# A change to a kernel

A Trainium2 kernel in raw Bass. Each change is traced through the code before it is run; then its result is given, and at the end why.

## The inputs

From the reference program:

~~~python
D_MODEL = 1024
BATCH = 1
SEQ = 256
DEPTH = 2
D_MIX = D_MODEL
MLA_HEADS = 8
NOPE_DIM = 64
ROPE_DIM = 32
V_DIM = 64
QK_DIM = NOPE_DIM + ROPE_DIM
Q_RANK = 256
KV_RANK = 128
MLA_WIDTH = MLA_HEADS * V_DIM
LRU_WIDTH = D_MIX - MLA_WIDTH
LRU_BLOCKS = 8
LRU_BLOCK = LRU_WIDTH // LRU_BLOCKS
CONV_WIDTH = 4
LRU_C = 8.0
IN_SPLITS = (Q_RANK, Q_RANK + KV_RANK, Q_RANK + KV_RANK + ROPE_DIM,
             Q_RANK + KV_RANK + ROPE_DIM + LRU_WIDTH)
IN_COLS = Q_RANK + KV_RANK + ROPE_DIM + 2 * LRU_WIDTH
D_FF = 2816
N_EXPERTS = 8
TOP_K = 2
D_FF_EXPERT = 3584
N_DENSE = (DEPTH + 1) // 2
N_MOE = DEPTH // 2
ROPE_THETA = 10000.0
Q_BLOCK = 128
EPS = 1e-6
kernel_name = "hymba_mla_rglru_moe_adaln_trunk"
~~~

The reference program's inputs, by name, type and shape:

~~~text
x: float32 [1, 256, 1024]
c: float32 [1, 1024]
positions: int32 [1, 256]
w_ada: float32 [2, 2, 1024, 3072]
b_ada: float32 [2, 2, 3072]
norm_gain: float32 [2, 2, 1024]
w_in: float32 [2, 1024, 1440]
latent_gain: float32 [2, 384]
w_q_up: float32 [2, 256, 768]
w_kv_up: float32 [2, 128, 1024]
q_gain: float32 [2, 96]
k_gain: float32 [2, 96]
conv_w: float32 [2, 4, 512]
conv_b: float32 [2, 512]
w_a: float32 [2, 8, 64, 64]
b_a: float32 [2, 512]
w_x: float32 [2, 8, 64, 64]
b_x: float32 [2, 512]
lru_lambda: float32 [2, 512]
out_gain: float32 [2, 1024]
w_out: float32 [2, 1024, 1024]
ffn_w_gate: float32 [1, 1024, 2816]
ffn_w_up: float32 [1, 1024, 2816]
ffn_w_down: float32 [1, 2816, 1024]
router_w: float32 [1, 1024, 8]
moe_w_gate: float32 [1, 8, 1024, 3584]
moe_w_up: float32 [1, 8, 1024, 3584]
moe_w_down: float32 [1, 8, 3584, 1024]
~~~

## The kernel

This version passes the check below. Parts that the changes do not touch are left out, as marked.

~~~python
from contextlib import ExitStack
import numpy as np
import concourse.bass as bass
from concourse import mybir
from concourse.alu_op_type import AluOpType as ALU
F32 = mybir.dt.float32
F32R = mybir.dt.float32r
I32 = mybir.dt.int32
U32 = mybir.dt.uint32
ACT = mybir.ActivationFunctionType
AX = mybir.AxisListType.X
P = 128
# ... lines 13 to 19 left out
SPLITS = 3
# ... lines 21 to 25 left out
def trunk(nc, x_in, c_in, pos_in, w_ada, b_ada, norm_gain, w_in, latent_gain, w_q_up, w_kv_up, q_gain, k_gain,
          conv_w, conv_b, w_a, b_a, w_x, b_x, lru_lambda, out_gain, w_out, ffn_gate, ffn_up, ffn_down,
          router_w, moe_gate, moe_up, moe_down, out):
    _, SEQ, D = x_in.shape
# ... lines 30 to 38 left out
    HALF = ROPE // 2
# ... lines 40 to 43 left out
    NE = router_w.shape[2]
    D_FFE = moe_gate.shape[3]
    LAT = Q_RANK + KV_RANK + ROPE
    NT = SEQ // P
    KD = D // P
    LT = LRU // P
# ... lines 50 to 57 left out
    with ExitStack() as ctx:
        def sb(name, cols, dt=F32):
            return ctx.enter_context(nc.sbuf_tensor(name, [P, cols], dt))
# ... lines 61 to 65 left out
        def sem(name):
            if name not in sems:
                sems[name] = ctx.enter_context(nc.semaphore(name))
            return sems[name]
        ps = ctx.enter_context(nc.psum_tensor("ps", [P, 8, 512], F32))
        PIECE = KD * EW
        HALFP = PIECE // 2
        arena = sb("arena", SLOTS * PIECE)
        CELL = 3 * D
        CELLS = SLOTS * PIECE // CELL
# ... lines 76 to 79 left out
        F, Fr = two_views("F", 3724)
        ident = sb("ident", P)
# ... lines 82 to 84 left out
        ones = sb("ones", P)
        zero = sb("zero", 2)
        iota = sb("iota", SEQ + 1)
        colA = sb("colA", 126)
        colB = sb("colB", 96)
        adav = sb("adav", 4 * 24)[:, :].rearrange("p (a n) -> p a n", a=4)
# ... lines 91 to 94 left out
        st = sb("st", 48)
        rs = sb("rs", 48)
        mx = sb("mx", 2 * H)
        den = sb("den", 2 * H)
        mark = sb("mark", 16)
# ... lines 100 to 105 stand in the diff
        tokens, tokensr = two_views("tokens", 3 * D)
        def part(buf, at, *dims):
            n = int(np.prod(dims))
            v = buf[:, at:at + n]
            if len(dims) == 1:
                return v
            names = "abcd"[:len(dims)]
            return v.rearrange(f"p ({' '.join(names)}) -> p {' '.join(names)}",
                               **{k: d for k, d in zip(names[1:], dims[1:])})
        xn = part(F, 0, NT, D)
# ... lines 116 to 128 left out
        wbd = part(work, 2560, 2, LT, P)
# ... lines 130 to 161 left out
        hnat = part(F, 0, NT, D)
        e_tg = part(F, 2048, EW)
        e_hid = part(F, 2560, EW)
        fTs_last = part(Fr, 2048, 2, EFT * P)
        sel = part(F, 3072, NT, P)
        swTr = part(Fr, 3328, NT * P)
# ... lines 168 to 175 stand in the diff
        gacc = lq.rearrange("p i n -> p (i n)")
        ynat = hT[:, 0:KD // 2, :].rearrange("p k n -> p (k n)")
        moe_gate_acc = part(tokens, 2 * D, D)
        moe_gate_bias = tokens[0:1, 0:D]
        gate_row = hT[:, KD // 2:KD, :].rearrange("p k n -> p (k n)")
# ... lines 181 to 186 left out
        SPLIT0, TOKENS = CELLS, CELLS + 2 * SPLITS * HALFP // CELL
        def place(cell, cols):
            if cell < CELLS:
                return arena[:, cell * CELL:cell * CELL + cols]
            if cell < TOKENS:
                return split[:, (cell - SPLIT0) * CELL:(cell - SPLIT0) * CELL + cols]
            return tokens[:, 0:cols]
# ... lines 194 to 198 left out
        fills = [("ada", 0, k, c, []) for k, c in enumerate(SS0)]
        fills += [("win", 0, 0, SPLIT0, [])]
        fills += [("gate", 0, i, None, []) for i in range(7)]
        fills += [("win", 0, 1, SPLIT0 + 1, [])]
        fills += [("ada", 1, 0, TOKENS, [("ada_row", 4)]), ("ada", 1, 1, 0, [])]
# ... lines 204 to 214 stand in the diff
        STEPS = [("gate", 0, k) for k in range(KD)] + [("ada", 1, k) for k in range(KD)]
        STEPS += [("gate", 1, k) for k in range(KD)] + [("ada", 2, k) for k in range(KD)]
        STEPS += [("ada", 3, k) for k in range(KD)]
        step = {name: n + 1 for n, name in enumerate(STEPS)}
# ... lines 219 to 248 left out
        pieces = [("g", 0), ("u", 0)]
# ... lines 250 to 259 left out
        for kind, a, i, cell, _ in fills:
# ... lines 261 to 263 left out
        for kind, a, i, cell, _ in late:
# ... lines 265 to 273 left out
            eng.wait_ge(late_sem(cell) if (kind, a) == ("ada", 2) else fill_sem(cell), value)
# ... lines 275 to 285 left out
        def gate_piece(a, i):
            k0, n, cell, at = GATE[a][i]
            return (part(place(cell, CELL)[:, at:at + n * D], 0, n, D),
                    w_ada[0, a, k0 * P:(k0 + n) * P, 2 * D:].rearrange("(k p) n -> p k n", p=P))
        def unit(kind, c):
            at = (WORK0 + 2 * (c % 3)) * CELL + "gud".index(kind) * HALFP
            return arena[:, at:at + HALFP]
        TABLE = 2 * NE + 1
        COUNT = 2 * TABLE
# ... lines 295 to 299 left out
        def piece_half(j):
            j = j % HP
            at = piece_slot(j // 2) * PIECE + (j % 2) * HALFP
            return arena[:, at:at + HALFP]
        def bank2(b, n=2):
            return ps[:, b:b + n, :].rearrange("p b n -> p (b n)")
# ... lines 306 to 311 stand in the diff
        rec_ms = (7, 16)
        block = ctx.enter_context(nc.Block())
        @block.sync
        def _(sp):
            sp.dma_start(x[:, :, :], x_in[0].rearrange("(t p) d -> p t d", p=P)).then_inc(sem("x_in"), 16)
            def piece(i, e):
                kind, c = pieces[i]
                at = piece_slot(i) * PIECE
# ... lines 320 to 323 left out
                else:
                    w = moe_gate if kind == "g" else moe_up
                    src = w[0, es, :, c * EW:(c + 1) * EW].rearrange("e (k p) f -> p (e k) f", p=P)
# ... lines 327 to 333 stand in the diff
                if kind == "moe":
# ... lines 335 to 344 left out
                if kind == "ada":
                    w = ada_cols(a)
                    sp.dma_start(place(cell, w), w_ada[a // 2, a % 2, i * P:(i + 1) * P, 0:w]).then_inc(s, 16)
# ... lines 348 to 377 left out
            sp.wait_ge(sem("meta"), 1)
            passes = sp.value_load(meta[0:1, COUNT:COUNT + 1], min_val=NE, max_val=2 * NE)
# ... lines 380 to 390 left out
        def _(pool):
            g = nc.gpsimd
            g.memset(ident[:, :], 0.0).then_inc(sem("g0"), 1)
            g.memset(ones[:, :], 1.0).then_inc(sem("g0"), 1)
# ... lines 395 to 402 left out
            g.affine_select(out=ident[:, :], in_=ident[:, :], compare_op=ALU.not_equal, fill=1.0, base=0,
                            pattern=[[-1, P]], channel_multiplier=1).then_inc(sem("consts"), 1)
            g.affine_select(out=tri, in_=tri, compare_op=ALU.is_gt, fill=0.0, base=0,
                            pattern=[[1, P]], channel_multiplier=-1).then_inc(sem("consts"), 1)
            g.affine_select(out=mask, in_=mask, compare_op=ALU.is_ge, fill=NEG, base=0,
                            pattern=[[-1, P]], channel_multiplier=1).then_inc(sem("consts"), 1)
            g.iota(iota[:, :], pattern=[[1, SEQ + 1]], base=0, channel_multiplier=0,
                   allow_small_or_imprecise_dtypes=True).then_inc(sem("consts"), 1)
            for l in range(DEPTH):
                if l:
                    pool.wait_ge(sem("ada_step"), step["ada", 3, 1])
                    pool.wait_ge(sem("xT_ps"), tile_count(2, 1))
                else:
# ... lines 416 to 426 stand in the diff
                        for name, value in waits:
# ... lines 428 to 432 left out
                        if kind == "bias":
                            g.dma_start(ffn_gate_bias, b_ada[0, 1, 2 * D:].unsqueeze(0))\
                                .then_inc(sem("late_bias_in"), 16)
# ... lines 436 to 438 left out
            pool.wait_ge(sem("ada_red"), 4)
            g.dma_start(moe_gate_bias, b_ada[1, 1, 2 * D:].unsqueeze(0)).then_inc(sem("late_bias_in"), 16)
# ... lines 441 to 448 stand in the diff
            tr = nc.tensor.transpose
            def ada_rows(k):
                w = place(wait_fill(pe, "ada", 0, k), 2 * D)
# ... lines 452 to 454 left out
                last.then_inc(sem("ada_row"), 1)
# ... lines 456 to 459 left out
            def ada_columns(acc, js, bank, last_step):
                pe.wait_ge(sem("ada_step"), last_step)
# ... lines 462 to 465 left out
            def ada_reduce(acc, n, bank, last_step):
                ada_columns(acc, range(n), bank, last_step).then_inc(sem("ada_red"), 1)
            def norm_transposes():
                for t in range(NT):
                    pe.wait_ge(sem("xn"), t + 1)
# ... lines 471 to 479 left out
                pe.wait_ge(sem("xn"), 2 * n + t + 1)
# ... lines 481 to 487 left out
            def mixer(l):
# ... lines 489 to 497 left out
                    row_columns(rowbuf, 6).then_inc(sem("ada_red"), 1)
# ... lines 499 to 502 left out
                    pe.wait_ge(sem("x_new"), 2 * NT)
# ... lines 504 to 534 left out
                        last.then_inc(sem("rec_ps"), 1)
# ... lines 536 to 546 left out
                        pe.wait_ge(sem("ada_step"), step["gate", 0, KD - 1])
                        gate_row_sums(gacc, 2)
                last.then_inc(sem("rec_ps"), 1)
# ... lines 550 to 586 left out
                for half in range(2):
                    mm(ps[:, 4 + half, :].rearrange("p (h n) -> p h n", h=4), identr[:, :], four, start=True, stop=False,
                       skip_group_check=True)
                    for h in range(4 * half, 4 * half + 4):
                        last = mm(ps[:, 4 + half, (h % 4) * P:(h % 4 + 1) * P], qT[0:QK, h, 0:P], kT[0:QK, h, 0:P],
# ... lines 592 to 598 stand in the diff
                for b in range(4):
                    bank = (6, 7, 0, 1)[b]
                    mm(ps[:, bank, :].rearrange("p (h n) -> p h n", h=2)[:, :, P:2 * P], identr[:, :], two,
                       start=True, stop=False, skip_group_check=True)
                    for h in (2 * b, 2 * b + 1):
                        last = mm(ps[:, bank, (h % 2) * SEQ:(h % 2 + 1) * SEQ], qT[0:QK, h, P:2 * P], kT[0:QK, h, :],
                                  start=False, stop=True, skip_group_check=True)
# ... lines 606 to 612 stand in the diff
                    last = tr(ps[:, 4 + h // 4, (h % 4) * P:(h % 4 + 1) * P], s0[:, h, :], ident[:, :])
                last.then_inc(sem("pT_ps"), 1)
# ... lines 615 to 644 left out
                parts = [part(place(wait_fill(pe, "wout", l, i), 3 * D), 0, 3, D) for i in range(3)]
# ... lines 646 to 663 left out
                for t in range(NT):
                    for half in range(2):
                        if t == 1 and half == 1:
                            pe.wait_ge(sem("ms"), rec_ms[l])
# ... lines 668 to 673 stand in the diff
                    mm(out_, h, xh, start=first, stop=False, skip_group_check=True)
                    mm(out_, h, xl, start=False, stop=False, skip_group_check=True)
                    return mm(out_, lo, xh, start=False, stop=last_, skip_group_check=True)
# ... lines 677 to 711 left out
            def experts():
                def logits(t):
# ... lines 714 to 716 left out
                    last.then_inc(sem("lg_ps"), 1)
                tile_transposes(3, 0)
                for i in range(SPLITS):
                    mm(ps[:, 0, 0:1], ident[:, :], zero[:, 0:1], start=True, stop=True).then_inc(sem("w_used"), 1)
# ... lines 721 to 733 left out
                pe.wait_ge(sem("chosen"), 1)
                both = rs[:, 0:NT * NE]
                first = rs[:, 0:NE].unsqueeze(1).broadcast_to([P, 2, NE])
                mm(ps[:, 2, 0:2 * NE], tri, both, start=True, stop=False, skip_group_check=True)
# ... lines 738 to 749 stand in the diff
                last_spread(passes)
            def gather(p):
                pe.wait_ge(sem("sel"), p + 1)
                for k in range(KD):
                    for t in range(NT):
                        last = mm(ps[:, 2 + k // 4, (k % 4) * P:(k % 4 + 1) * P], hnat[:, t, k * P:(k + 1) * P],
# ... lines 756 to 766 stand in the diff
                pe.wait_ge(sem("yl"), p + 1)
                pe.wait_ge(sem("hT_lo"), 2 * p + 2)
# ... lines 769 to 783 left out
            def one_pass(p):
# ... lines 785 to 790 left out
                for j in range(HP):
# ... lines 792 to 812 left out
                            last = triple(ps[:, 2 * (c % 2) + (kind == "u"), :], hTh[:, kk, :], hTl[:, kk, :],
                                          (j % SPLITS, k * EW), EW, kk == 0, kk == KD - 1)
# ... lines 815 to 827 stand in the diff
                    if j == SWT_AFTER:
# ... lines 829 to 833 left out
            tr(ps[:, 0, P:P + 96], rowsB[0:96, :], ident[0:96, 0:96]).then_inc(sem("cols_ps"), 1)
# ... lines 835 to 842 left out
        def _(act):
# ... lines 844 to 852 left out
            for at, v in ((CB, conv_b), (BA, b_a), (BX, b_x), (LM, lru_lambda)):
                act.dma_start(r[at:at + 8, :], v.rearrange("l (j p) -> (l j) p", p=P)).then_inc(s, 16)
# ... lines 855 to 858 left out
            for l in range(DEPTH):
                for i, v in enumerate((q_gain, k_gain)):
# ... lines 861 to 881 stand in the diff
                for j in range(KD // 2):
                    last = A(hT[:, j, t * P:(t + 1) * P], ps[:, tile_bank(n, t), j * P:(j + 1) * P], ACT.Identity,
                             bias=adav[:, n, j:j + 1], scale=adaA[:, n, j:j + 1])
# ... lines 885 to 899 stand in the diff
                act.wait_ge(sem("ada_row"), KD)
                A(rowbuf, ps[:, 7, :], ACT.Copy).then_inc(sem("row_sb"), 1)
                act.wait_ge(sem("xT_ps"), 1)
                act.wait_ge(sem("mod"), 1)
# ... lines 904 to 907 left out
            def mixer(l):
                norm(2 * l)
                for t in range(NT):
                    act.wait_ge(sem("cn"), 2 * l + t + 1)
                    for i, (a, b) in enumerate(((0, Q_RANK), (Q_RANK, RAW), (RAW, LAT))):
                        last = A(sq[:, t, a:b], cn[:, t, a:b], ACT.Square, scale=float((b - a) ** -0.5),
# ... lines 914 to 920 stand in the diff
                for i in range(LT):
# ... lines 922 to 924 left out
                act.wait_ge(sem("rec_ps"), 2 * l + 2)
                A(gr, bank2(0).rearrange("p (i n) -> p i n", i=LT), ACT.Copy).then_inc(sem("rec_sb"), 1)
                act.wait_ge(sem("rec_sb"), l + 1)
                A(lq, gr, ACT.Square).then_inc(sem("g_sq"), 1)
                def squares(t):
# ... lines 930 to 939 left out
                    A(v_sb[:, t, :].rearrange("p (h n) -> p h n", h=H), kv[:, :, NOPE:NOPE + V], ACT.Copy,
                      scale=rs[:, 33 + 3 * t:34 + 3 * t]).then_inc(sem("v"), 1)
# ... lines 942 to 960 left out
                def exps(n, buf, b0, keys, at, heads):
                    act.wait_ge(sem("nmax"), 3 * l + n + 1)
                    per = 512 // keys
                    for h in heads:
                        src = ps[:, b0 + (h - heads[0]) // per, (h % per) * keys:(h % per + 1) * keys]
                        last = A(buf[:, h, :], src, ACT.Exp, bias=mx[:, at + h:at + h + 1], scale=SCALE,
                                 accum_out=den[:, at + h:at + h + 1])
# ... lines 968 to 994 left out
                for t in range(NT):
                    A(part(work, (11776, 12288)[t], H * V), osb[:, t, :, :].rearrange("p h n -> p (h n)"), ACT.Square,
                      accum_out=st[:, t:t + 1]).then_inc(sem("ss_o"), 1)
# ... lines 998 to 1009 left out
                else:
                    act.wait_ge(sem("piece0_in"), 16)
                    act.wait_ge(sem("wout_done"), 12)
                    A(wh[:, 0, :], piece_half(0), ACT.Copy).then_inc(sem("w_hi"), 1)
            def dense():
                def high(n):
# ... lines 1016 to 1019 left out
                    A(wh[:, n % SPLITS, :], unit(kind, c), ACT.Copy).then_inc(sem("f_hi"), 1)
                sum_squares(1)
                for t in range(NT):
                    evacuate_tile(1, t)
                    for half, ready in enumerate(("hT_act", "hT_dve")):
                        act.wait_ge(sem(ready), tile_count(1, t))
                        A(hh[:, 4 * half:4 * half + 4, t * P:(t + 1) * P], hT[:, 4 * half:4 * half + 4, t * P:(t + 1) * P],
                          ACT.Copy).then_inc(sem("hh"), 1)
                high(1)
                high(2)
                for n, (kind, c) in enumerate(units):
                    if kind == "u":
                        act.wait_ge(sem("f_wused"), n + 1)
                        A(f_tg, ps[:, 2 * (c % 2), :], ACT.Tanh, scale=0.5).then_inc(sem("f_tanh"), 1)
                        act.wait_ge(sem("f_hid"), c + 1)
                        A(fh[:, c % 2, :], f_hid, ACT.Copy).then_inc(sem("fh"), 1)
# ... lines 1036 to 1042 stand in the diff
                for t in range(NT):
                    act.wait_ge(sem("hnat_ps"), t + 1)
# ... lines 1045 to 1051 stand in the diff
                act.wait_ge(sem("meta"), 1)
                passes = act.value_load(meta[0:1, COUNT:COUNT + 1], min_val=NE, max_val=2 * NE)
                with act.Fori(0, passes) as p:
                    one_pass(p)
            def high(p, j):
# ... lines 1057 to 1060 left out
                A(wh[:, j % SPLITS, :], piece_half(j), ACT.Copy).then_inc(sem("w_hi"), 1)
            def high_h(p):
                for half in range(2):
                    act.wait_ge(sem("gath_ps"), 2 * p + half + 1)
                    A(hTh[:, half * 4:half * 4 + 4, :].rearrange("p k n -> p (k n)"), ps[:, 2 + half, :], ACT.Copy)\
                        .then_inc(sem("hT_hi"), 1)
            def one_pass(p):
                for j in range(HP):
                    if j == 0:
                        act.wait_ge(sem("y_sb"), p + 1)
                        A(yh, ynat, ACT.Copy).then_inc(sem("yh"), 1)
# ... lines 1072 to 1094 left out
        def _(dve):
            v = nc.vector
            chain = [0]
            def link(ins):
                chain[0] += 1
                ins.then_inc(sem("dve"), 1)
                dve.wait_ge(sem("dve"), chain[0])
            roots = [0]
            def steps(kind, a, ks):
                for k in ks:
                    n = step[kind, a, k]
                    if kind == "ada":
                        w = place(wait_fill(dve, "ada", a, k), ada_cols(a))
                        acc = place((0, TOKENS, 0, TOKENS)[a], ada_cols(a))
                    else:
                        if a == 0:
                            dve.wait_ge(sem("gate_in"), 16 * len(GATE[0]))
                        else:
                            dve.wait_ge(sem("late_gate_in"), 16 * len(GATE[1]))
                        k0, _, cell, at = [g for g in GATE[a] if g[0] <= k][-1]
                        w = place(cell, CELL)[:, at + (k - k0) * D:at + (k - k0 + 1) * D]
                        acc = gacc
                    if k == 0:
                        ins = v.tensor_scalar(acc, w, cact[:, 0:1], None, ALU.mult)
                    else:
                        ins = v.scalar_tensor_tensor(out=acc, in0=w, scalar=cact[:, k:k + 1], in1=acc, op0=ALU.mult,
                                                     op1=ALU.add)
                    ins.then_inc(sem("ada_step"), 1)
                    dve.wait_ge(sem("ada_step"), n)
            def rstd(n, inv, at=0, src=None):
                roots[0] += 1
                v.tensor_scalar(st[:, at:at + n], st[:, at:at + n] if src is None else src, inv, EPS, ALU.mult, ALU.add)\
                    .then_inc(sem("ms"), 1)
                dve.wait_ge(sem("root"), roots[0])
                link(v.reciprocal(rs[:, at:at + n], rs[:, at:at + n]))
            def normalise(n, t):
                dve.wait_ge(sem("ss_n"), 2 * n + t + 1)
                rstd(1, 1.0 / D, t)
                if n == 0:
                    dve.wait_ge(sem("x_in"), 16)
                v.tensor_scalar(xn[:, t, :], x[:, t, :], rs[:, t:t + 1], None, ALU.mult).then_inc(sem("xn"), 1)
# ... lines 1136 to 1139 left out
            v.tensor_copy(colB[:, :], ps[:, 0, P:P + 96]).then_inc(sem("cols_in"), 1)
# ... lines 1141 to 1146 left out
            v.tensor_copy(mark[:, 4:5], cact[:, 0:1]).then_inc(sem("setup"), 1)
            dve.wait_ge(sem("g0"), 5)
            v.tensor_copy(cpad[:, :, 31], cact[:, :]).then_inc(sem("cpad"), 1)
# ... lines 1150 to 1156 stand in the diff
                    link(v.reciprocal(z, z))
                    link(v.tensor_tensor(z, z, m2ls[:, :], ALU.mult))
# ... lines 1159 to 1167 left out
                if i == 1:
# ... lines 1169 to 1186 left out
                    v.tensor_copy(mark[:, 5:6], cact[:, 0:1]).then_inc(sem("ang"), 1)
                if i == 2:
                    dve.wait_ge(sem("a_set"), 4)
                    v.tensor_copy(mark[:, 6:7], cact[:, 0:1]).then_inc(sem("setup"), 1)
# ... lines 1191 to 1193 left out
            def modulation(a):
                dve.wait_ge(sem("ada_red"), (1, 2, 3, 4)[a])
                n = 2 * KD
                if a == 0:
                    link(v.tensor_tensor(adav[:, 0, 0:16].rearrange("p (r i) -> p r i", r=4),
# ... lines 1199 to 1205 stand in the diff
            def gate_broadcast(a, bank):
                dve.wait_ge(sem("grow_ps"), a + 1)
                dve.wait_ge(sem("bias_in"), 16 * (a // 2 + 1))
                v.tensor_tensor(gate_home(a), bank2(bank), gate_home(a), ALU.add).then_inc(sem("gate_ok"), 1)
            def norm(n):
# ... lines 1211 to 1216 left out
                dve.wait_ge(sem("mod"), 1)
# ... lines 1218 to 1221 left out
            def evacuate_tile(n, t):
                dve.wait_ge(sem("xT_ps"), tile_count(n, t))
                dve.wait_ge(sem("mod"), n + 1)
                for j in range(KD // 2, KD):
                    last = v.tensor_scalar(hT[:, j, t * P:(t + 1) * P],
                                           ps[:, tile_bank(n, t) + 1, (j - 4) * P:(j - 3) * P],
                                           adaA[:, n, j:j + 1], adav[:, n, j:j + 1], ALU.mult, ALU.add)
                last.then_inc(sem("hT_dve"), 1)
# ... lines 1230 to 1238 left out
                    ins.then_inc(sem("x_new"), 1)
# ... lines 1240 to 1243 left out
            def rope_tables(l):
                for i in range(2):
                    g1, g2 = (gains[:, 2 * l + i:2 * l + i + 1, a:a + HALF].broadcast_to([P, NT, HALF])
# ... lines 1247 to 1258 left out
            def mixer(l):
# ... lines 1260 to 1262 left out
                rope_tables(l)
                if l == 0:
# ... lines 1265 to 1271 stand in the diff
                for t in range(NT):
                    dve.wait_ge(sem("lat_ps"), 2 * l + t + 1)
# ... lines 1274 to 1282 left out
                v.tensor_scalar(st[:, 40:46], lat, EPS, None, ALU.add).then_inc(sem("ms"), 1)
                dve.wait_ge(sem("root"), roots[0])
                v.reciprocal(rs[:, 32:38], rs[:, 40:46]).then_inc(sem("rl"), 1)
# ... lines 1286 to 1306 left out
                def heads(t):
# ... lines 1308 to 1325 left out
                    last.then_inc(sem("ms"), 1)
                    roots[0] += 1
                    dve.wait_ge(sem("root"), roots[0])
# ... lines 1329 to 1344 left out
                dve.wait_ge(sem("qkT_ps"), 4 * l + 4)
# ... lines 1346 to 1352 stand in the diff
                v.tensor_copy(PT[:, 0, :, :].rearrange("p h n -> p (h n)"), bank2(4)).then_inc(sem("pT_d"), 1)
# ... lines 1354 to 1393 left out
                def update(t, half, n, scale):
# ... lines 1395 to 1400 left out
                    if n and half:
                        ins.then_inc(sem("x_new"), 1)
# ... lines 1403 to 1405 left out
                rstd(NT, 1.0 / (H * V))
# ... lines 1407 to 1412 stand in the diff
                        .then_inc(sem("gate_ok"), 1)
# ... lines 1414 to 1423 left out
                update(0, 1, 1, rs[:, 4:5])
# ... lines 1425 to 1431 stand in the diff
                    dve.wait_ge(sem("f_hi"), n + 1)
                    v.tensor_tensor(wl[:, n % SPLITS, :], unit(*units[n]), wh[:, n % SPLITS, :].bitcast(F32),
                                    ALU.subtract).then_inc(sem("f_lo"), 1)
                def low_tokens(t):
                    ts = slice(t * P, (t + 1) * P)
                    for half in range(2):
                        hs = slice(4 * half, 4 * half + 4)
# ... lines 1439 to 1444 stand in the diff
                low(1)
                low(2)
                for n, (kind, c) in enumerate(units):
# ... lines 1448 to 1461 left out
                    if kind == "u" and c == 2:
                        steps("gate", 1, (6,))
                        dve.wait_ge(sem("late_bias_in"), 16)
                        v.tensor_tensor(gacc[0:1, :], gacc[0:1, :], ffn_gate_bias, ALU.add).then_inc(sem("gate_ok"), 1)
                        dve.wait_ge(sem("gate_ok"), 2)
                        steps("gate", 1, (7,))
# ... lines 1468 to 1474 stand in the diff
                normalise(2, 0)
                down_update(1, 1)
                normalise(2, 1)
            def experts():
# ... lines 1479 to 1483 left out
                for t in range(NT):
                    dve.wait_ge(sem("lg_ps"), t + 1)
# ... lines 1486 to 1490 left out
                link(v.tensor_tensor(one.rearrange("p t r e -> p (t r) e"),
                                     iota[:, 0:NE].unsqueeze(1).broadcast_to([P, 2 * NT, NE]),
                                     idf.rearrange("p t r -> p (t r)").unsqueeze(2).broadcast_to([P, 2 * NT, NE]),
                                     ALU.is_equal))
                chosen = rs[:, 0:NT * NE]
# ... lines 1496 to 1503 stand in the diff
                per = part(F, 2724, NE)
                inc = part(F, 2716, NE)
                v.tensor_scalar(per, ps[:, 2, 2 * NE:3 * NE], float(P), 1.0, ALU.is_gt, ALU.add)
                for t in range(NT):
                    last = v.tensor_scalar(sel[:, t, :], iota[:, 1:P + 1], posm[:, t, 0:1], None, ALU.is_equal)
                last.then_inc(sem("sel"), 1)
                dve.wait_ge(sem("sel"), 1)
# ... lines 1511 to 1528 left out
                link(v.tensor_scalar(st[:, 10:12], st[:, 8:10], 0.5, 0.5, ALU.mult, ALU.add))
                link(v.tensor_scalar(st[:, 8:10], st[:, 8:10], -0.5, 0.5, ALU.mult, ALU.add))
                for r, w in ((0, st[:, 8:10]), (1, st[:, 10:12])):
# ... lines 1532 to 1538 stand in the diff
                passes = dve.value_load(meta[0:1, COUNT:COUNT + 1], min_val=NE, max_val=2 * NE)
                with dve.Fori(0, passes) as p:
# ... lines 1541 to 1558 left out
            def select(p):
                e = dve.value_load(meta[0:1, bass.ds(p, 1)], min_val=0, max_val=NE - 1)
                second = dve.value_load(meta[0:1, bass.ds(p + TABLE, 1)], min_val=0, max_val=1)
# ... lines 1562 to 1568 stand in the diff
            def one_pass(p):
                for j in range(HP):
# ... lines 1571 to 1587 left out
                    if j in turn_after:
                        c = turn_after[j]
                        dve.wait_ge(sem("fT_hi"), p * ECHUNKS + c + 1)
# ... lines 1591 to 1596 stand in the diff
                        dve.wait_ge(sem("w_used"), (p + 1) * HP + SPLITS)
                        dve.wait_ge(sem("swT"), p + 1)
                        v.scalar_tensor_tensor(out=ynat, in0=bank2(4), scalar=w_slot, in1=gate_row, op0=ALU.mult,
# ... lines 1600 to 1624 left out
~~~

## The check

Each version is built for the chip and then run in the instruction-level simulator with its race detector on. The run must end, and the outputs must be finite and agree with the reference within bounds. A version can fail by a data race, a semaphore race, a deadlock, NaN or inf, wrong values, a read of memory that it has not written, or a refusal by the build. The simulator fills memory that was never written with NaN and refuses most reads of bytes that still belong to an earlier tile. The race detector takes semaphore waits and drains, with what follows from them, as order. Queue order serves between TensorE's matmuls and transposes, except in the row-tile case below; on another engine it does not order a compute instruction's write after an earlier compute instruction's read, whatever the distance. It also counts as data races, when nothing orders them, two engines on one PSUM bank and 32-partition quadrant, reads included; two matmuls from different row tiles of one tiling mode into one bank and quadrant; and two Pool instructions in which different Q7 cores both read or both write the same 16 partitions, the cores being counted from each operand's start partition. A wait on an engine's compute instruction covers its earlier compute instructions. Most reads of SBUF or PSUM bytes last written under another tensor's name are refused, padding included.

## Change 1, to the kernel above

~~~diff
--- before.py
+++ after.py
@@ -100,6 +100,8 @@
         posm = sb("posm", NT * NE)[:, :].rearrange("p (t e) -> p t e", t=NT)
         wts = sb("wts", NT * NE)[:, :].rearrange("p (t e) -> p t e", t=NT)
         meta = sb("meta", 2 * (2 * NE + 1) + 1, I32)
+        slot_row = sb("slot_row", 1, U32)
+        h_rows = nc.dram_tensor("h_rows", (SEQ, D), F32, kind="Internal").ap()
         split, splitr = two_views("split", 2 * SPLITS * HALFP)
         wh = splitr[:, 0:SPLITS * HALFP].rearrange("p (s n) -> p s n", s=SPLITS)
         wl = splitr[:, SPLITS * HALFP:].rearrange("p (s n) -> p s n", s=SPLITS)
@@ -168,8 +170,9 @@
         swT = swTr.bitcast(F32)
         yh = part(tokensr, 2 * KD * P, D)
         yl = part(Fr, 2048, D)
-        w_tok = rs[:, 32:34]
-        w_slot = rs[:, 34:35]
+        w_row = rs[:, 32:36].rearrange("p (t c) -> p t c", t=NT)
+        w_slot = rs[:, 36:37]
+        hrow = part(F, 0, D)
         rowbuf = part(work, 12800, 512)
         cpad = part(work, 17728, KD, 63)
         pick = part(work, 18232, 8)
@@ -204,11 +207,13 @@
         fills += [("win", 0, 2, SPLIT0 + 2, [])]
         fills += [("ada", 1, 2, 1, []), ("ada", 1, 3, 2, [])]
         fills += [("win", 0, 3, SPLIT0 + 3, [])]
+        fills += [("ada", 1, 4, 5, [("ada_row", 6)])]
         fills += [("bias", 0, 0, None, [])]
-        fills += [("ada", 1, 4, 5, [("ada_row", 6)]), ("ada", 1, 5, 6, []), ("ada", 1, 6, 8, [("ada_row", 8)]),
-                  ("ada", 1, 7, 7, [("ada_red", 1)])]
+        fills += [("ada", 1, 5, 6, [])]
         fills += [("small", 0, 0, None, [("wbd_zero", 1)])]
-        fills += [("wout", 0, i, SPLIT0 + (0, 1, 3)[i], [("rec_ps", 2)] if i == 0 else []) for i in range(3)]
+        fills += [("ada", 1, 6, TOKENS - 1, [("rec_ps", 2)])]
+        fills += [("ada", 1, 7, 0, [("ada_step", 8 + 2)])]
+        fills += [("wout", 0, i, SPLIT0 + (0, 1, 3)[i], [("ada_step", 8 + 7)] if i == 2 else []) for i in range(3)]
         GATE = (((0, 1, 1, 2 * D), (1, 1, 2, 2 * D), (2, 1, TOKENS, 2 * D), (3, 1, 5, 2 * D), (4, 1, 6, 2 * D),
                  (5, 1, 7, 2 * D), (6, 2, 4, 512)),
                 ((0, 3, 1, 0), (3, 3, 2, 0), (6, 2, 0, 0)))
@@ -306,6 +311,7 @@
         up_done = {c: 2 * pieces.index(("u", c)) + 1 for c in range(ECHUNKS)}
         turn_after = {up_done[c] + (2 if c < ECHUNKS - 1 else 1): c for c in range(ECHUNKS)}
         GATHER_AFTER = up_done[ECHUNKS - 1]
+        ROWS_AFTER = 2 * pieces.index(("d", 3))
         SWT_AFTER = SPLIT_H_AFTER = GATHER_AFTER + 2
         assert (ECHUNKS - 1) % 2 == 0
         silu_after = {j: c for c, j in up_done.items()}
@@ -327,7 +333,7 @@
                     dst = part(arena, at, KD, EW)
                 sp.dma_start(dst, src).then_inc(sem(f"piece{piece_slot(i)}_in"), 16)
             for n, (kind, a, i, cell, waits) in enumerate(fills):
-                if n == 1:
+                if n == 3:
                     sp.wait_ge(sem("rowsA_in"), 16 * 12)
                 for name, value in waits:
                     sp.wait_ge(sem(name), value)
@@ -416,11 +422,10 @@
                     pool.wait_ge(sem("cols_in"), 1)
                     pool.wait_ge(sem("xT_ps"), 1)
                     pool.wait_ge(sem("setup"), 2)
-                g.memset(wbd[:, 0, :, :], 0.0).then_inc(sem("g2"), 1)
-                g.memset(wbd[:, 1, :, :], 0.0).then_inc(sem("g2"), 1)
+                g.memset(wbd[:, 0, :, :], 0.0).then_inc(sem("pad"), 1)
+                g.memset(wbd[:, 1, :, :], 0.0).then_inc(sem("pad"), 1)
                 g.memset(xp[:, :, 0:TAPS - 1], 0.0).then_inc(sem("pad"), 1)
-                pool.wait_ge(sem("g2"), 2 * (l + 1))
-                pool.wait_ge(sem("pad"), l + 1)
+                pool.wait_ge(sem("pad"), 3 * (l + 1))
                 g.memset(mark[:, 0:1], 0.0).then_inc(sem("wbd_zero"), 1)
                 if l == 0:
                     for kind, a, k, cell, waits in late:
@@ -441,8 +446,20 @@
             pool.wait_ge(sem("hnat_ps"), 2)
             g.memset(swT, 0.0).then_inc(sem("no_outputs"), 1)
             g.memset(ynat, 0.0).then_inc(sem("no_outputs"), 1)
-            pool.wait_ge(sem("no_outputs"), 2)
+            g.iota(w_row[:, :, 1:2], pattern=[[P, NT], [1, 1]], base=0, channel_multiplier=1,
+                   allow_small_or_imprecise_dtypes=True).then_inc(sem("no_outputs"), 1)
+            pool.wait_ge(sem("no_outputs"), 3)
             g.memset(mark[:, 3:4], 0.0).then_inc(sem("y_sb"), 1)
+            pool.wait_ge(sem("hnat"), 2)
+            g.dma_start(h_rows.rearrange("(t p) d -> p t d", p=P), hnat).then_inc(sem("late_bias_in"), 16)
+            pool.wait_ge(sem("meta"), 1)
+            pool.wait_ge(sem("late_bias_in"), 48)
+            passes = pool.value_load(meta[0:1, COUNT:COUNT + 1], min_val=NE, max_val=2 * NE)
+            with pool.Fori(0, passes) as p:
+                pool.wait_ge(sem("slot_row"), p + 1)
+                pool.value_load(meta[0:1, bass.ds(p, 1)], min_val=0, max_val=NE - 1)
+                g.indirect_dma_start(hrow, None, h_rows, bass.IndirectOffsetOnAxis(ap=slot_row[:, 0:1], axis=0))\
+                    .then_inc(sem("hrow"), 16)
         @block.tensor
         def _(pe):
             mm = nc.tensor.matmul
@@ -592,7 +609,8 @@
                                   start=False, stop=True, skip_group_check=True)
                 last.then_inc(sem("s_ps"), 1)
                 turn_qk(1)
-                ada_reduce(place(TOKENS, 3 * D), 2 * KD, 2, step["ada", 2 * l + 1, KD - 1])
+                if l == 1:
+                    ada_reduce(place(TOKENS, 3 * D), 2 * KD, 2, step["ada", 3, KD - 1])
                 pe.wait_ge(sem("qT"), 2 * l + 2)
                 pe.wait_ge(sem("kT"), 2 * l + 2)
                 two = maskr.unsqueeze(1).broadcast_to([P, 2, P])
@@ -606,7 +624,8 @@
                     if b % 2:
                         last.then_inc(sem("s_ps"), 1)
                 pe.wait_ge(sem("xr"), l + 1)
-                pe.wait_ge(sem("mod"), 2 * l + 2)
+                if l == 1:
+                    pe.wait_ge(sem("mod"), 4)
                 gates(0, range(LT))
                 pe.wait_ge(sem("p"), 3 * l + 1)
                 for h in range(H):
@@ -668,6 +687,8 @@
                         project(t, half, LT, 2 * t + half)
             def dense():
                 tile_transposes(1, 0)
+                pe.wait_ge(sem("x_new"), 1)
+                ada_reduce(place(TOKENS, 3 * D), 2 * KD, 0, step["ada", 1, KD - 1])
                 tile_transposes(1, 1)
                 def triple(out_, w, xh, xl, first, last_):
                     h, lo = (s[:, w[0], w[1]:w[1] + P] for s in (wh, wl))
@@ -738,12 +759,12 @@
                 mm(ps[:, 2, NE:3 * NE].rearrange("p (a e) -> p a e", a=2), ones[:, :], first, start=False, stop=False,
                    skip_group_check=True)
                 mm(ps[:, 2, 2 * NE:3 * NE], ones[:, :], rs[:, NE:2 * NE], start=False, stop=True, skip_group_check=True)\
-                    .then_inc(sem("rank_ps"), 1)
+                    .then_inc(sem("lg_ps"), 1)
                 pe.wait_ge(sem("hnat"), 2)
                 gather(0)
                 pe.wait_ge(sem("meta"), 1)
                 weights(0)
-                pe.wait_ge(sem("gate_row"), 1)
+                pe.wait_ge(sem("gate_row"), 2)
                 passes = pe.value_load(meta[0:1, COUNT:COUNT + 1], min_val=NE, max_val=2 * NE)
                 with pe.Fori(0, passes) as p:
                     one_pass(p)
@@ -756,11 +777,22 @@
                                   sel[:, t, :], start=(t == 0), stop=(t == NT - 1))
                     if k % 4 == 3:
                         last.then_inc(sem("gath_ps"), 1)
+            def slot_rows(p):
+                pe.wait_ge(sem("sel"), p + 1)
+                for t in range(NT):
+                    last = mm(ps[:, 7, 0:1], sel[:, t, :], w_row[:, t, 1:2], start=(t == 0), stop=(t == NT - 1))
+                last.then_inc(sem("row_ps"), 1)
+            def turn_rows(p):
+                pe.wait_ge(sem("hrow"), 16 * p)
+                for k in range(KD):
+                    last = tr(ps[:, 2 + k // 4, (k % 4) * P:(k % 4 + 1) * P], hrow[:, k * P:(k + 1) * P], ident[:, :])
+                    if k % 4 == 3:
+                        last.then_inc(sem("gath_ps"), 1)
             def weights(p):
                 for t in range(NT):
                     tr(ps[:, 7, t * P:(t + 1) * P], sel[:, t, :], ident[:, :])
                 for t in range(NT):
-                    last = mm(ps[:, 7, NT * P:NT * P + 1], sel[:, t, :], w_tok[:, t:t + 1], start=(t == 0),
+                    last = mm(ps[:, 7, NT * P:NT * P + 1], sel[:, t, :], w_row[:, t, 0:1], start=(t == 0),
                               stop=(t == NT - 1))
                 last.then_inc(sem("swT_ps"), 1)
             def spread(p):
@@ -815,13 +847,17 @@
                     last.then_inc(sem("w_used"), 1)
                     if j == 2:
                         spread(p)
+                    if j == ROWS_AFTER:
+                        slot_rows(p + 1)
                     if j == GATHER_AFTER:
-                        gather(p + 1)
+                        turn_rows(p + 1)
                     if j in turn_after:
                         c = turn_after[j]
                         pe.wait_ge(sem("e_hid"), p * ECHUNKS + c + 1)
                         if c == 1:
                             pe.wait_ge(sem("swT"), p + 1)
+                        if c == 5:
+                            pe.wait_ge(sem("slot_row"), p + 1)
                         for f in range(EFT):
                             last = tr(ps[:, 6 + c % 2, f * P:(f + 1) * P], e_hid[:, f * P:(f + 1) * P], ident[:, :])
                         last.then_inc(sem("fT_ps"), 1)
@@ -861,21 +897,27 @@
                     act.dma_start(gains[:, 2 * l + i, :], v[l:l + 1, NOPE:QK].broadcast_to([P, ROPE]))\
                         .then_inc(sem("gains_in"), 16)
             act.dma_start(rw, router_w[0].rearrange("(k p) e -> p k e", p=P)).then_inc(sem("rw_in"), 16)
+            act.wait_ge(sem("x_in"), 16)
+            for t in range(NT):
+                A(xn[:, t, :], x[:, t, :], ACT.Square, accum_out=st[:, t:t + 1]).then_inc(sem("ss_n"), 1)
             act.wait_ge(sem("cols_in"), 1)
             A(cact[:, :], colA[:, C0:C0 + KD], ACT.Tanh, scale=0.5).then_inc(sem("a_set"), 1)
             A(m2ls[:, :], colA[:, LM:LM + 8], ACT.Abs).then_inc(sem("a_set"), 1)
             act.wait_ge(sem("a_set"), 2)
             A(m2ls[:, :], m2ls[:, :], ACT.Exp, scale=-1.0).then_inc(sem("a_set"), 1)
+            roots = [0]
+            def root(n, at=0):
+                roots[0] += 1
+                act.wait_ge(sem("ms"), roots[0])
+                A(rs[:, at:at + n], st[:, at:at + n], ACT.Sqrt).then_inc(sem("root"), 1)
+            root(1, 0)
+            root(1, 1)
             act.wait_ge(sem("ang"), 1)
             A(cs.rearrange("p t i n -> p i t n"), ang, ACT.Sin).then_inc(sem("a_set"), 1)
             act.wait_ge(sem("consts"), 3)
             A(identr[:, :], ident[:, :], ACT.Copy).then_inc(sem("a_set"), 1)
             A(maskr, mask, ACT.Copy).then_inc(sem("a_set"), 1)
-            roots = [0]
-            def root(n, at=0):
-                roots[0] += 1
-                act.wait_ge(sem("ms"), roots[0])
-                A(rs[:, at:at + n], st[:, at:at + n], ACT.Sqrt).then_inc(sem("root"), 1)
+            A(mark[:, 8:9], ones[:, 0:1], ACT.Sqrt)
             def evacuate_tile(n, t):
                 act.wait_ge(sem("xT_ps"), tile_count(n, t))
                 act.wait_ge(sem("mod"), n + 1)
@@ -885,15 +927,12 @@
                 last.then_inc(sem("hT_act"), 1)
             def sum_squares(n):
                 for t in range(NT):
-                    if n:
-                        act.wait_ge(sem("x_new"), 2 * (n - 1) + t + 1)
+                    act.wait_ge(sem("x_new"), 2 * (n - 1) + t + 1)
                     A(xn[:, t, :], x[:, t, :], ACT.Square, accum_out=st[:, t:t + 1]).then_inc(sem("ss_n"), 1)
                     root(1, t)
             def norm(n):
-                if n == 0:
-                    act.wait_ge(sem("x_in"), 16)
-                sum_squares(n)
                 if n:
+                    sum_squares(n)
                     for t in range(NT):
                         evacuate_tile(n, t)
                     return
@@ -914,7 +953,7 @@
                                  accum_out=st[:, 32 + 3 * t + i:33 + 3 * t + i])
                 last.then_inc(sem("ss_l"), 1)
                 root(3 * NT, 40)
-                act.wait_ge(sem("pad"), l + 1)
+                act.wait_ge(sem("pad"), 3 * (l + 1))
                 act.wait_ge(sem("rec_ps"), 2 * l + 1)
                 A(xp[:, :, TAPS - 1:], bank2(6).rearrange("p (i n) -> p i n", i=LT), ACT.Copy).then_inc(sem("xp"), 1)
                 act.wait_ge(sem("xp"), l + 1)
@@ -1036,7 +1075,7 @@
                     if n + SPLITS < len(units):
                         high(n + SPLITS)
                 act.wait_ge(sem("grow_ps"), 2)
-                A(gacc, bank2(2), ACT.Copy).then_inc(sem("ffn_gate"), 1)
+                A(gacc, bank2(2), ACT.Copy).then_inc(sem("gate_row"), 1)
             def experts():
                 norm(3)
                 high(0, 1)
@@ -1045,7 +1084,7 @@
                     A(hnat[:, t, :], bank2(4 + 2 * t), ACT.Copy).then_inc(sem("hnat"), 1)
                 act.wait_ge(sem("grow_ps"), 4)
                 A(gate_row, bank2(0), ACT.Copy).then_inc(sem("gate_row"), 1)
-                act.wait_ge(sem("w_dif"), 1)
+                act.wait_ge(sem("chosen"), 2)
                 A(st[:, 8:10], st[:, 8:10], ACT.Tanh, scale=0.5).then_inc(sem("w_exp"), 1)
                 high_h(0)
                 high(0, 2)
@@ -1150,7 +1189,7 @@
             dve.wait_ge(sem("consts"), 1)
             v.tensor_reduce(pick, ident.rearrange("p (g r) -> p r g", g=4)[:, 0:8, :], AX, ALU.add)\
                 .then_inc(sem("cpad"), 1)
-            for i in range(4):
+            for i in (3, 0, 1, 2):
                 if i == 0:
                     z, z2, pz = st[:, 0:8], st[:, 8:16], st[:, 16:24]
                     link(v.tensor_scalar(z, m2ls[:, :], 2.0, None, ALU.add))
@@ -1199,7 +1238,7 @@
                                          ps[:, 6, 0:32].rearrange("p (i r) -> p r i", i=4)[:, 0:4, :],
                                          colB[:, 0:16].rearrange("p (r i) -> p r i", r=4), ALU.add))
                 else:
-                    link(v.tensor_tensor(adav[:, a, 0:n], ps[:, (0, 2, 0, 2)[a], 0:n], colB[:, 24 * a:24 * a + n], ALU.add))
+                    link(v.tensor_tensor(adav[:, a, 0:n], ps[:, (0, 0, 0, 2)[a], 0:n], colB[:, 24 * a:24 * a + n], ALU.add))
                 v.scalar_tensor_tensor(out=adaA[:, a, :], in0=adav[:, a, 8:16], scalar=1.0,
                                        in1=colA[:, NG + 8 * a:NG + 8 * a + 8], op0=ALU.add, op1=ALU.mult)\
                     .then_inc(sem("mod"), 1)
@@ -1265,7 +1304,7 @@
                     steps("gate", 0, range(KD))
                     steps("ada", 1, range(5))
                     gate_broadcast(0, 2)
-                    steps("ada", 1, (5, 6, 7))
+                    steps("ada", 1, (5,))
                 else:
                     gate_broadcast(2, 6)
                     steps("ada", 3, range(KD))
@@ -1346,7 +1385,8 @@
                 v.tensor_copy(kT[0:QK, :, P:2 * P], ps[0:QK, 0:2, :].rearrange("p b (h n) -> p (b h) n", h=4))\
                     .then_inc(sem("kT"), 1)
                 taps((TAPS - 1,))
-                modulation(2 * l + 1)
+                if l == 1:
+                    modulation(3)
                 row_max(1, 6, 2, SEQ, 0)
                 row_max(2, 0, 2, SEQ, 4)
                 dve.wait_ge(sem("pT_ps"), 3 * l + 1)
@@ -1407,6 +1447,8 @@
                 for t in range(NT):
                     for half in range(2):
                         update(t, half, 0, rs[:, t:t + 1])
+                    if l == 0:
+                        steps("ada", 1, (6 + t,))
                 if l == 1:
                     dve.wait_ge(sem("late_bias_in"), 32)
                     v.tensor_tensor(moe_gate_acc[0:1, :], moe_gate_acc[0:1, :], moe_gate_bias, ALU.add)\
@@ -1425,7 +1467,8 @@
                 update(1, 0, 1, rs[:, 5:6])
                 normalise(2 * l + 1, 0)
                 update(1, 1, 1, rs[:, 5:6])
-                evacuate_tile(2 * l + 1, 0)
+                if l == 1:
+                    evacuate_tile(3, 0)
                 normalise(2 * l + 1, 1)
             def dense():
                 def low(n):
@@ -1439,6 +1482,8 @@
                         dve.wait_ge(sem("hh"), 2 * t + half + 1)
                         v.tensor_tensor(hl[:, hs, ts], hT[:, hs, ts], hh[:, hs, ts].bitcast(F32), ALU.subtract)\
                             .then_inc(sem("hl"), 1)
+                modulation(1)
+                evacuate_tile(1, 0)
                 low_tokens(0)
                 evacuate_tile(1, 1)
                 low_tokens(1)
@@ -1468,7 +1513,7 @@
                     if kind == "d" and 1 <= c < 1 + KD:
                         steps("ada", 2, (c - 1,))
                 modulation(2)
-                dve.wait_ge(sem("ffn_gate"), 1)
+                dve.wait_ge(sem("gate_row"), 1)
                 down_update(0, 0)
                 down_update(0, 1)
                 down_update(1, 0)
@@ -1496,8 +1541,8 @@
                 v.tensor_tensor(chosen.rearrange("p (t e) -> p t e", t=NT), one[:, :, 0, :], one[:, :, 1, :],
                                 ALU.add).then_inc(sem("chosen"), 1)
                 v.tensor_tensor(st[:, 8:10].unsqueeze(2), top[:, :, 1:2], top[:, :, 0:1], ALU.subtract)\
-                    .then_inc(sem("w_dif"), 1)
-                dve.wait_ge(sem("rank_ps"), 1)
+                    .then_inc(sem("chosen"), 1)
+                dve.wait_ge(sem("lg_ps"), NT + 1)
                 dve.wait_ge(sem("chosen"), 1)
                 link(v.scalar_tensor_tensor(out=posm.rearrange("p t e -> p (t e)"), in0=ps[:, 2, 0:NT * NE], scalar=1.0,
                                             in1=chosen, op0=ALU.add, op1=ALU.mult))
@@ -1532,7 +1577,7 @@
                     last = v.tensor_tensor(one[:, :, r, :], one[:, :, r, :], bc(w, NE), ALU.mult)
                 link(last)
                 link(v.tensor_tensor(wts, one[:, :, 0, :], one[:, :, 1, :], ALU.add))
-                v.tensor_copy(w_tok.unsqueeze(2), wts[:, :, 0:1]).then_inc(sem("meta"), 1)
+                v.tensor_copy(w_row[:, :, 0:1], wts[:, :, 0:1]).then_inc(sem("meta"), 1)
                 low_h(0)
                 low(0, 1)
                 low(0, 2)
@@ -1562,7 +1607,7 @@
                 slots = iota[:, bass.ds(second * P + 1, P)]
                 for t in range(NT):
                     v.tensor_scalar(sel[:, t, :], slots, posm[:, t, bass.ds(e, 1)], None, ALU.is_equal)
-                v.tensor_copy(w_tok.unsqueeze(2), wts[:, :, bass.ds(e, 1)]).then_inc(sem("sel"), 1)
+                v.tensor_copy(w_row[:, :, 0:1], wts[:, :, bass.ds(e, 1)]).then_inc(sem("sel"), 1)
             def add(p, t):
                 dve.wait_ge(sem("spread_ps"), 2 * p + t + 1)
                 v.tensor_tensor(x[:, t, :], x[:, t, :], bank2(2 + 2 * t), ALU.add).then_inc(sem("x_add"), 1)
@@ -1591,6 +1636,9 @@
                         high, low_ = fT_parts(c)
                         v.tensor_tensor(low_, ps[:, 6 + c % 2, :], high.bitcast(F32), ALU.subtract)\
                             .then_inc(sem("fT_lo"), 1)
+                    if j == ROWS_AFTER + 2:
+                        dve.wait_ge(sem("row_ps"), p + 1)
+                        v.tensor_copy(slot_row[:, 0:1], ps[:, 7, 0:1]).then_inc(sem("slot_row"), 1)
                     if j == SPLIT_H_AFTER:
                         low_h(p + 1)
                     if j == HP - 1:
~~~

### Trace

1. The hunks in order.
- New `slot_row` (U32, one column) and DRAM `h_rows`.
- `w_tok` becomes `w_row` (`rs` 32:36), `w_slot` moves to `rs` 36, and `hrow` is F 0:1024.
- The fills are reordered: ada 1,6 goes to cell TOKENS-1, ada 1,7 to cell 0, and wout i=2 waits on `ada_step` 15.
- `ROWS_AFTER` is new. The SP rowsA wait moves from n=1 to n=3.
- `g2` is folded into `pad`.
- Pool gets an iota, a store to `h_rows` and a gather loop.
- PE: layer 0's `ada_reduce` moves to dense, bank 0, and the `mod` wait before `gates` is kept only for l=1.
- `rank_ps` joins `lg_ps`, `ffn_gate` joins `gate_row`, `w_dif` joins `chosen`.
- `slot_rows` (bank 7) and `turn_rows` (banks 2, 3) replace `gather(p + 1)`.
- ACT does the first squares and roots early. DVE takes setup index 3 first.
- DVE steps ada 1,6 and 1,7 move into the update loop, and `modulation(1)` with `evacuate_tile(1, 0)` moves into dense.

2. Row numbers. The iota gives 128t + p, and `h_rows` is stored as "(t p) d -> p t d", so token p of tile t is row 128t + p. The matmul of `sel[:, t, :]` with column 1 of `w_row` puts that row number on its slot. An empty slot gets row 0, which is in bounds and finite. Its weight is still the one-hot sum, 0, and its `swT` column is 0, so it contributes nothing.

3. Does the gather overwrite `hnat` while it is read? `hrow` is `hnat[:, 0, :]`. The readers are the store to `h_rows` and `gather(0)`. Pool waits `late_bias_in` 48 before the loop, which covers the store. The first gather also waits `slot_row` 1, which follows `row_ps` 1, which PE issues after `gather(0)`. Closed.

4. Loop counts. In pass 0 `turn_rows(1)` waits `hrow` 16, and Pool's iteration 0 supplies 16. In pass p the wait is 16(p+1), and the last one equals 16·passes. DVE rewrites `slot_row` in pass p+1 only after `row_ps` p+2, which PE issues after its `hrow` wait. No slack is missing.

5. Bank 7. `slot_rows` runs at the first half of d3, whose operands need chunk 3's split values, taken from bank 7. Before c=5 transposes into bank 7, PE waits `slot_row` p+1. The select that raises `sel` to p+2 stands among lines left out, so its place relative to `ROWS_AFTER` cannot be read.

6. Merged semaphores. `pad` takes three increments per layer, all from Pool, and both printed waits use 3(l+1). `lg_ps` is raised only by PE, and its third increment is the rank. `chosen` is raised twice by DVE; PE wants 1 and ACT wants 2. `gate_row` is raised twice by ACT; DVE wants 1 and PE wants 2. The third `late_bias_in` DMA needs `hnat`, which follows DVE's wait for 32. These all close.

7. Cells. CELL is 3072 and the split buffer is 12288 columns, so it holds four cells, SPLIT0 to SPLIT0+3, and TOKENS-1 is SPLIT0+3. Ada 1,6 replaces win 3 there after `rec_ps` 2. Cell 0 held ada 1,1, and step 10 is its consumption. Wout i=2 then replaces ada 1,6 in SPLIT0+3, and `step["ada", 1, 6]` is 8+7 = 15. As overwrites of consumed data these are correctly guarded. The late list that later refills cell 0 is left out.

8. Can `ada_step` reach 15 before wout i=2 is needed? Layer 0's DVE prologue now runs gate 0 (steps 1-8), `steps("ada", 1, range(5))` (9-13) and `steps("ada", 1, (5,))` (14). It stops at 14. Step 15 comes only from the new lines after `update(t, half, 0, rs[:, t:t + 1])`: `if l == 0: steps("ada", 1, (6 + t,))`. With t=0 that follows `update(0, 0, 0)` and `update(0, 1, 0)`.

9. What do those updates need? They add the scaled output projection to x, so they consume PSUM that PE's projections fill. On PE, at mixer level, stands `parts = [part(place(wait_fill(pe, "wout", l, i), 3 * D), 0, 3, D) for i in range(3)]`. The comprehension runs fully when the instructions are issued, and `wait_fill` emits `eng.wait_ge(... fill_sem(cell), value)`. So PE queues waits for wout 0, 1 and 2 before any matmul that uses a part. Attention's half needs only k-tiles 0-3, in parts 0 and 1, but the wait for part 2 precedes it all the same.

10. Could an earlier fill of SPLIT0+3 satisfy that wait? The cell receives win 3, then ada 1,6, then wout i=2. A correct value must stand for the third fill, that is 48 at 16 each. The bookkeeping lines are left out, but a smaller value would let PE read ada data as wout.

11. The cycle by hand, layer 0. SP issues ada 1,6 after `rec_ps` 2, ada 1,7 after step 10, wout 0 and wout 1, then holds at `ada_step` >= 15 with the count at 14. PE passes the waits for wout 0 and 1 and holds at wout 2. DVE reaches `update(0, 0, 0)` and holds for the projection. Step 15 sits behind that update in DVE's own queue. Before the change steps 6 and 7 ran in the prologue, so no such loop existed. No other engine raises `ada_step`.

12. The remaining places, briefly. Dense's `ada_reduce` in bank 0 waits `x_new` 1, after tile 0's updates. The dropped `mod` wait leaves `kT` and `qT` waits that cover DVE's read of banks 2 and 3 in `gate_broadcast(0, 2)`. The DVE copy to column 0 and Pool's iota to column 1 of `w_row` touch different bytes.

13. Weighing. The late refill of cell 0 and the place of the select are only unseen. The loop SP (wout 2 waits step 15) → DVE (step 15 behind update of tile 0) → PE (projection behind wout 2) → SP is fixed by queue order on every schedule, and it is met in layer 0, before anything of the new gather runs. The run is expected to stop there, with three engines waiting on one another.

Verdict before the run: it deadlocks (chance of passing: 10 in 100).

### Result

The version deadlocked.

~~~text
DeadlockException: Deadlock detected!
simulate(): machine quiescent with 8 timeline(s) still parked — deadlock:
  Core 0: DVE waits for PE, PE waits for SP, SP waits for DVE.
  The program has branches, so an instruction said to be still to come may never run.
  Core 0: DVE is stuck at I-4646 (TensorScalarPtr, kernel.py:1438): wout_done (Sem130) is 0 and must be >= 1. PE I-865 (Matmult, kernel.py:667) would add 1, but comes 4 instructions after I-861, where PE is stuck; 15 more instructions would add to it.
  Core 0: PE is stuck at I-861 (EventSemaphore, just before kernel.py:667): place12_in (Sem116) is 32 and must be >= 48. SP I-96 (DMACopy, kernel.py:366) would add 16, but SP is stuck at it; 2 more instructions would add to it.
  Core 0: SP is stuck at I-96 (DMACopy, kernel.py:366): ada_step (Sem120) is 14 and must be >= 15. DVE I-4656 (TensorScalarPtr, kernel.py:1159) would add 1, but comes 6 instructions after I-4646, where DVE is stuck; 25 more instructions would add to it.
  Core 0: PL is stuck at I-461 (DMACopy, kernel.py:436): ada_step (Sem120) is 14 and must be >= 16. DVE I-4656 (TensorScalarPtr, kernel.py:1159) would add 1, but comes 6 instructions after I-4646, where DVE is stuck; 25 more instructions would add to it.
  Core 0: ACT is stuck at I-3672 (Activation, kernel.py:912): ms (Sem203) is 6 and must be >= 7. DVE I-4672 (TensorScalarPtr, kernel.py:1165) would add 1, but comes 16 instructions after I-4646, where DVE is stuck; 11 more instructions would add to it.
~~~

## Trying a fix

Step 11 found this loop. `place12_in` at 32 of 48 is PE's wait for wout 2, `ada_step` at 14 of 15 holds SP, and DVE waits for `wout_done` 1. Step 15 must precede the updates, yet follow `rec_ps` 2; after DVE's `qkT_ps` wait it does both.

~~~diff
--- before.py
+++ after.py
@@ -1388,4 +1388,6 @@
                 if l == 1:
                     modulation(3)
+                else:
+                    steps("ada", 1, (6,))
                 row_max(1, 6, 2, SEQ, 0)
                 row_max(2, 0, 2, SEQ, 4)
@@ -1448,6 +1450,6 @@
                     for half in range(2):
                         update(t, half, 0, rs[:, t:t + 1])
-                    if l == 0:
-                        steps("ada", 1, (6 + t,))
+                    if l == 0 and t == 1:
+                        steps("ada", 1, (7,))
                 if l == 1:
                     dve.wait_ge(sem("late_bias_in"), 32)
~~~

Step 15 now needs only the ada 1,6 fill, which waits `rec_ps` 2, raised by PE ahead of the attention transposes. SP can then issue wout 2 and the updates can run. Step 16 stays behind them, but no wout fill waits for it. What remains is the part never reached so far: the reduction in bank 0, whose neighbouring bank users are partly left out, and the new gather loop. Those make the larger risk. Chance of passing: 69 in 100.

The patched version passed the check.

The run confirms that the cycle is gone, under the simulator; no chip ran it. The patch cures it and keeps the cells, but gives up step 6's place between the updates. That `rec_ps` 2 precedes DVE's `qkT_ps` wait rests partly on left-out lines. "Must" follow holds only with ada 1,6 in SPLIT0+3, by `("ada", 1, 6, TOKENS - 1, [("rec_ps", 2)])`; the cell choice in `fills` was another place to mend.

## Why change 1 failed

A semaphore wait is safe from deadlock only if no engine's queue puts the awaited increment behind work that the wait itself holds back. Before the change, steps 6 and 7 stood in DVE's prologue and layer 0's wout fills waited on nothing later than `rec_ps` 2. A chip would hang too: the Trainium skill's page on debugging hangs lists unsatisfiable semaphore waits as a cause. No chip run is shown.

The trace in hindsight. The forecast was right. Step 11 decided it, on the count of 14 from step 8 and the early wait of step 9; step 10's 48 is the value PE waited for. Step 9's claim about which parts attention needs, and step 11's that `update(0, 0, 0)` waits for the projection, rested on left-out lines; the message supports the latter. Step 2 calls an empty slot's part of `swT` a column; the transposes of `sel` in `weights` put a slot on a partition, so it is a row, and the conclusion stands. Step 5 left the place of the select open, step 7 the late refill of cell 0. The patched version keeps those lines and cells, so its pass settles both doubts under the simulator. No second fault showed.

To carry over. When a change delays a step on one engine and reuses that step's buffer for a later load, check whether the step now sits behind work that needs that load, by following each engine's queue and the semaphore counts.
